# A change to a kernel

A Trainium2 kernel in raw Bass. Each change is traced through the code before it is run; then its result is given, and at the end why.

## The inputs

From the reference program:

~~~python
D_MODEL = 1024
BATCH = 1
SEQ = 512
DEPTH = 2
A_HEADS = 16
A_KV_HEADS = 4
A_HEAD_DIM = 64
A_REP = A_HEADS // A_KV_HEADS
IDX_HEADS = 8
IDX_DIM = 64
IDX_TOPK_MAX = 256
Q_BLOCK = 128
A_Q = A_HEADS * A_HEAD_DIM
A_KV = A_KV_HEADS * A_HEAD_DIM
A_IN = A_Q + 2 * A_KV + IDX_HEADS * IDX_DIM + IDX_DIM + IDX_HEADS
A_SPLITS = (A_Q, A_Q + A_KV, A_Q + 2 * A_KV, A_Q + 2 * A_KV + IDX_HEADS * IDX_DIM,
            A_Q + 2 * A_KV + IDX_HEADS * IDX_DIM + IDX_DIM)
B_HEADS = 4
B_DK = D_MODEL // 2 // B_HEADS
B_DV = D_MODEL // B_HEADS
B_GATE_RANK = 16
B_GATE_TAU = 16.0
B_CHUNK = 64
B_QK = B_HEADS * B_DK
B_V = B_HEADS * B_DV
B_IN = 2 * B_QK + 2 * B_V + B_GATE_RANK
B_SPLITS = (B_QK, 2 * B_QK, 2 * B_QK + B_V, 2 * B_QK + 2 * B_V)
D_FF = 4 * D_MODEL
ROPE_THETA = 500000.0
ROT_DIM = A_HEAD_DIM // 4
LN_EPS = 1e-5
RMS_EPS = 1e-6
DN_ALPHA = (2 * DEPTH) ** 0.25
DN_BETA = (8 * DEPTH) ** -0.25
N_A_LAYERS = (DEPTH + 1) // 2
N_B_LAYERS = DEPTH // 2
DEPTH_2 = 1
def setup_inputs(seed=0):
    out = dict(first_inputs(seed))
    for name, value in second_inputs(seed + 1).items():
        if name != "x":
            out[name + "_2"] = value
    return out
def setup_inputs(seed=0):
    import zlib
    import numpy as np
    out = dict(_drawn_inputs(seed))
    spreads = {}
    factors = {'b_b_a': 5.668,
     'b_g_norm': 8.0,
     'norm_mix_g_2': 8.0,
     'q_norm_g_2': 8.0,
     'k_norm_g_2': 8.0,
     'conv_b_2': 200.0,
     'mlstm_norm_g_2': 31.79,
     'norm_ffn_g_2': 11.503,
     'final_norm_g_2': 22.954}
    for name, (base, spread) in spreads.items():
        noise = np.random.default_rng([zlib.crc32(name.encode()), seed]).standard_normal(out[name].shape)
        drawn = base * np.exp(spread * noise) if base else spread * noise
        out[name] = jnp.asarray(drawn.astype(out[name].dtype))
    for name, factor in factors.items():
        out[name] = (out[name] * factor).astype(out[name].dtype)
    return out
~~~

## The kernel

This version passes the check below. Parts that the changes do not touch are left out, as marked.

~~~python
from contextlib import ExitStack
import numpy as np
import concourse.bass as bass
from concourse import mybir
F = mybir.dt.float32
R = mybir.dt.float32r
I32 = mybir.dt.int32
U8 = mybir.dt.uint8
ALU = mybir.AluOpType
ACT = mybir.ActivationFunctionType
AX = mybir.AxisListType.X
P = 128
T = 4
SEQ = 512
D = 1024
# ... lines 16 to 51 left out
    def up(self, *names):
        self.n += 1
        for name in names:
            self.value[name] = self.n
        return self.sem, 1
    def at(self, name):
        return self.sem, self.value.get(name, 0)
    def now(self):
        return self.sem, self.n
# ... lines 61 to 65 left out
    def wait_ge(self, sem, value):
        if value > self.seen.get(sem.name, 0):
            self.seen[sem.name] = value
            self.engine.wait_ge(sem, value)
class Count:
    def wait_ge(self, sem, value):
        return self
    def then_inc(self, sem, by):
        return self
# ... lines 75 to 81 left out
        self.of, self.read = {}, {}
        self.restart()
    def restart(self):
        self.order, self.user, self.before = list(range(8)), [None] * 8, {}
    def take(self, name, hold=False, among=range(8)):
        b = next(b for b in self.order if b in among)
        self.order.remove(b)
        if not hold:
            self.order.append(b)
        self.before[name], self.user[b], self.of[name] = self.user[b], name, b
        return b
# ... lines 93 to 101 left out
    def make(self, prepare):
        i = self.made
        self.made += 1
        self.prepared(i, prepare)
# ... lines 106 to 109 left out
    def take(self, prepare, look=1):
        i = self.used
        while i in self.ada_of:
            i += 1
        self.used = i + 1
        self.reach(prepare, look)
        return i
# ... lines 117 to 148 left out
def weight_plan(a_w_in, a_w_o, b_w_in, b_w_o, mlp_w_up, mlp_w_down, w_ada_2, w_in_2, w_out_2, w_gate_2, w_up_2, w_down_2):
    chunks, slot_of, ada_of, mixed, folds = [], {}, {}, [], {}
# ... lines 151 to 189 left out
        folds[key, d] = tuple(parts[i] for i in ((0, 2, 1, 3) if key == "m3" else (0, 1, 2, 3)))
# ... lines 191 to 240 left out
    for r0 in (0, 512):
        plan(w2, r0, 4, 512, 256)
        parts, nk, n = chunks[-1]
# ... lines 244 to 269 left out
def program(nc, x, positions, a_w_in, a_w_o, b_w_in, b_w_a2, b_b_a, b_g_norm, b_w_o, ln_mix_g, ln_mix_b,
# ... lines 271 to 274 left out
    with ctx:
# ... lines 276 to 291 left out
        stats = sb("stats", [P, T, 2, 6])
        mv = sb("mv", [P, T, 2])
# ... lines 294 to 297 left out
        root = sb("root", [P, 16])
        den = sb("den", [P, 2, 2, 2])
        posi = sb("posi", [P, T], I32)
        epsilon = sb("epsilon", [P, 2])
        sb("margin", [P, 56])
        gb = sb("gb", [P, 2048])
# ... lines 304 to 315 left out
        with nc.sbuf_tensor("A", [P, 13312], F) as A:
# ... lines 317 to 329 left out
        bank = [ctx.enter_context(nc.psum_tensor(f"bank{i}", [P, 512], F)) for i in range(8)]
        sums = nc.dram_tensor("sums", (12, 2, T, P), F, kind="Internal").ap()
        rows_m = nc.dram_tensor("rows_m", (2, 4, SEQ), F, kind="Internal").ap()
        s_gemm = Signal(sem("s_gemm"))
# ... lines 334 to 337 left out
        s_act = Signal(sem("s_act"))
        s_low = Signal(sem("s_low"))
        s_xlow = Signal(sem("s_xlow"))
        s_xhalf = Signal(sem("s_xhalf"))
        s_row = Signal(sem("s_row"))
        s_step = Signal(sem("s_step"))
# ... lines 344 to 357 left out
        signals = [s_gemm, s_turn, s_mm, s_high, s_xhigh, s_act, s_low, s_xlow, s_xhalf, s_row, s_step, s_plow, s_pool]
        G_WA2, G_M2, G_QK, G_FIN = 5, 9, 11, 12
        banks = Banks()
        chunks, slot_of, ada_of, mixed, folds = weight_plan(a_w_in, a_w_o, b_w_in, b_w_o, mlp_w_up, mlp_w_down, w_ada_2, w_in_2, w_out_2,
                                            w_gate_2, w_up_2, w_down_2)
        slots = [(wh[:, 0], wl[:, 0]), (wh[:, 1], wl[:, 1]), (wh2, wl2), (wh3, wl3), (wal[:, 0], wal[:, 1]), (wxh, wxl)]
        last_in, slot_before = {}, {}
        for i, slot in slot_of.items():
# ... lines 366 to 372 stand in the diff
        place = {i: m for m, i in enumerate(fetched)}
        for iX, iZ, iY, iW in folds.values():
            place[iY], place[iW] = place[iX], place[iZ]
        def raw_of(i):
            return raw[:, place[i] % NRAW, :]
        def landed(i):
            m = place[i]
            return s_raw[m % NRAW], 16 * sum(len(chunks[fetched[k]][0]) for k in range(m % NRAW, m + 1, NRAW))
        fold_of = {i: (kd, part) for kd, four in folds.items() for part, i in enumerate(four)}
# ... lines 382 to 384 left out
        def released(i):
            kd, part = fold_of.get(i, (0, None))
            if part == 0:
                return [low_of(folds[kd][2]), s_step.at(("fold", kd, 3))]
            return [low_of(folds[kd][3] if part == 1 else i)]
# ... lines 390 to 400 left out
        BADA, GNC, MNC = col(576, 48), col(624, 8), col(640, 4)
        BA, CC, GM, GF, CVB = col(0, 4), col(8, 8), col(16, 8), col(24, 8), col(72, 8)
        CW = col(32, 40).rearrange("p (w k) -> p w k", k=8)
        GB = col(80, 16)
        SH1, SC1, SH2, SC2 = col(96, 8), col(104, 8), col(112, 8), col(120, 8)
        GC1, GC2 = col(240, 8), col(248, 8)
        mod_cols = [SH1, SC1, GC1, SH2, SC2, GC2]
        LNC = {(n, i): col(256 + 16 * j + 8 * i, 8) for j, n in enumerate(("mg", "mb", "fg", "fb")) for i in range(2)}
        CS1, CS2 = col(128, 8), col(136, 8)
        ln_rs = small[:, 144:148]
        mrs = small[:, 632:636]
        cond = small[:, 232:240]
        rs = small[:, 216:232]
# ... lines 414 to 439 left out
        bias = A[:, 7168:9216].rearrange("p (t n) -> p t n", t=T)
        tmp = A[:, 9216:11264].rearrange("p (t n) -> p t n", t=T)
        kd = A[:, 11264:13312].rearrange("p (t n) -> p t n", t=T)
        kd1 = gb[:, 1536:2048].rearrange("p (t n) -> p t n", t=T)
        ikf = A[0:72, 11264:11776]
        picked = gb[:, 1024:1536]
# ... lines 446 to 494 left out
        def xn(t):
            return A[:, 4096 + (t % 2) * 1024:5120 + (t % 2) * 1024]
# ... lines 497 to 536 left out
        def tensor_program(pe):
# ... lines 538 to 542 left out
            def parts(i):
                nk, ncol = chunks[i][1:3]
                H, L = (v[:, 0:nk * ncol].rearrange("p (k n) -> p k n", k=nk) for v in slots[slot_of[i]])
                return H, L, nk, ncol
# ... lines 547 to 554 left out
            def gemm_tok(key, n, x_key, ticks=0, last_ticks=None, after=None, before=None, x_ready=None, among=ANY):
# ... lines 556 to 558 left out
                while k0 < 8:
# ... lines 560 to 563 left out
                    H, L, nk, ncol = parts(i)
                    assert ncol == n, (ncol, n)
                    for t in range(T):
# ... lines 567 to 572 left out
                        for k in range(nk):
                            kk = k0 + k
                            if k == nk // 2:
                                w.wait_ge(*low_of(i))
                            w.wait_ge(*s_xlow.at(x_ready(t, kk) if x_ready else (x_key, kk)))
# ... lines 578 to 581 left out
                        names = [(key, t)] if k0 + nk == 8 else []
# ... lines 583 to 585 left out
                        if k0 + nk == 8:
# ... lines 587 to 590 left out
                    k0 += nk
            def gemm_T(key, x_key, ticks=0, at_end=None):
                i = cur.take(skip)
                H, L, nk, ncol = parts(i)
                assert nk == 8
                n = min(P, ncol)
                w.wait_ge(*low_of(i))
                for j in range(max(1, ncol // P)):
# ... lines 599 to 601 left out
                    for k in range(8):
                        w.wait_ge(*s_xlow.at((x_key, k)))
# ... lines 604 to 613 left out
            def panel_row(key, hi, lo, k0, ready, nk, first, i, t, cs=(0, 1), amid=None):
                for c in cs:
                    H, L = parts(i[c])[0:2]
                    if first:
                        banks.take((key, t, c))
                        w.wait_ge(*banks.free((key, t, c), s_act.sem))
# ... lines 620 to 627 stand in the diff
                        pe.matmul(o, X, L[:, k, :], start=False, stop=False)
                        step = pe.matmul(o, Y, H[:, k, :], start=False, stop=k == nk - 1)
                    step.then_inc(*s_gemm.up((key, t, c), *([("chunk", i[c])] if t == T - 1 else [])))
                if not first:
                    for c in cs:
                        banks.drop((key, t, c))
            def turn_row(key, t, src, ready):
                for q in range(4):
                    name = (key, t // 2, q)
                    if t % 2 == 0:
                        banks.take(name, True)
                        w.wait_ge(*banks.free(name, s_act.sem))
                    w.wait_ge(*ready)
                    for k in (2 * q, 2 * q + 1):
                        o = (k % 2) * 256 + (t % 2) * P
                        step = pe.transpose(bank[banks.of[name]][:, o:o + P], src[:, k * P:(k + 1) * P], ident)
                    names = [name] if t % 2 else []
                    if q == 3:
                        names.append((key, "row", t))
                    if names:
                        step.then_inc(*s_turn.up(*names))
                if t % 2:
                    for q in range(4):
                        banks.drop((key, t // 2, q))
# ... lines 652 to 660 left out
            def cross(row_key, hi, lo, k0, k_ready, nk, first, x_key, groups, src, ready):
                i = [cur.take(skip, len(groups) + 1), cur.take(skip, 0)]
                def row(t):
                    panel_row(row_key, hi, lo, k0, k_ready, nk, first, i, t)
                def turned(t):
                    turn_row(x_key, t, src(t), ready(t))
# ... lines 667 to 674 left out
                for p in range(2):
                    cols = slice(256 * p, 256 * p + 256)
                    for key, i in taken if p == 0 else taken[2:] + taken[:2]:
# ... lines 678 to 684 left out
                        for k in range(8):
                            w.wait_ge(*s_xlow.at((x_key, p, k)))
# ... lines 687 to 699 left out
            def first_half(key, hi, lo, ready, look=1):
# ... lines 701 to 703 left out
                for c in range(2):
                    i = cur.take(skip, look if c else 1)
                    H, L, nk, ncol = parts(i)
# ... lines 707 to 717 left out
            def first_by_pairs(key, x_key, src, ready):
                i = [cur.take(skip), cur.take(skip, 2)]
                for p in range(2):
                    for c in range(2):
                        H, L, nk, ncol = parts(i[c])
# ... lines 723 to 755 left out
            def fold(key, d):
# ... lines 757 to 760 left out
                for s in ORDER[key]:
                    part, k0 = FACTORS[s]
                    H, L = parts(four[part])[0:2]
# ... lines 764 to 792 left out
            def down_first(key):
                for c in range(2):
                    i = cur.take(skip)
                    H, L, nk, ncol = parts(i)
# ... lines 797 to 818 left out
            def attend(key, bufs, PTs, qv, kv_, vv_, nheads, grp, causal, q_ready):
# ... lines 820 to 824 left out
                def scores(u):
# ... lines 826 to 833 left out
                    for p in range(2):
                        half = slice(64 * p, 64 * p + 64)
# ... lines 836 to 914 left out
            for t in range(1, T):
                n = P * (t + 1)
                for hh in range(8):
                    half = slice(64 * (hh % 2), 64 * (hh % 2) + 64)
# ... lines 919 to 941 left out
            def normed(x_key):
                return lambda t: s_act.at((x_key, "row", t))
# ... lines 944 to 1033 left out
                gemm_tok(("v", n), 512, "x2", 2)
            def turned_y(t):
                if t > 1:
                    turn_row("y", t - 2, gv[:, t - 2], s_step.at(("y", t - 2)))
            gemm_tok(("r", 0), 512, "x2", 3)
            gemm_tok(("r", 1), 512, "x2", 3, 0, turned_y)
# ... lines 1040 to 1048 stand in the diff
                          amid=turn_first if t == T - 1 else None)
                ada_turn()
            i = [cur.take(skip), cur.take(skip)]
            def queries(t, q, amid=None, at=6):
                if q == 0:
                    banks.take(("q2", t), True)
                    w.wait_ge(*banks.free(("q2", t), s_act.sem))
                b = banks.of["q2", t]
                H, L = parts(i[q])[0:2]
                w.wait_ge(*low_of(i[q]))
                for k in range(4 * q, 4 * q + 4):
                    if k == at and amid is not None:
                        turn_alone("x4", amid, xn(amid), s_act.at(("xn", amid)))
                    w.wait_ge(*s_xlow.at(("x4", 0 if t < 2 else t, k)))
# ... lines 1063 to 1112 left out
            gemm_tok("k2", 272, "x4", 1)
            for n in range(2):
                gemm_T(("conv", n), "x4", 1)
            gemm_tok("og", 512, "x4", 1)
            for n in range(2, 4):
                gemm_T(("conv", n), "x4", 1)
            gemm_tok("v2", 512, "x4", 1, among=range(4, 8))
# ... lines 1120 to 1129 left out
                    w.wait_ge(*banks.free(("S", m, t), s_act.sem))
# ... lines 1131 to 1165 left out
            def first_column(c, i):
                for t in range(T):
                    banks.take(("o3", t, c), True)
                H, L, nk, ncol = parts(i)
# ... lines 1170 to 1208 left out
            for t, c in CORNERS:
# ... lines 1210 to 1212 left out
                for k in range(6):
# ... lines 1214 to 1216 left out
                    H, L = (v[:, k, c * 512:c * 512 + 512] if k < 2 else v[:, k - 2, :] for v in parts(j)[0:2])
# ... lines 1218 to 1223 left out
        def scalar_program(act):
# ... lines 1225 to 1255 left out
            def gemm_tok(key, n, evict, ticks=0, last_ticks=None, first=None, after=None):
                k0 = 0
                while k0 < 8:
# ... lines 1259 to 1261 left out
                    nk = chunks[cur.take(high)][1]
# ... lines 1263 to 1271 left out
                    k0 += nk
# ... lines 1273 to 1283 left out
            def scaled(dst, ps, gain, shift, k, signal, name):
                if shift is None:
                    act.activation(dst, ps, ACT.Copy, scale=gain[:, k:k + 1]).then_inc(*signal.up(name))
                else:
                    act.activation(dst, ps, ACT.Identity, bias=shift[:, k:k + 1], scale=gain[:, k:k + 1]).then_inc(*signal.up(name))
            def half(x_key, p, gain, shift, ks=range(8)):
                for k in ks:
                    name, n = ((x_key, p, k // 2), 2) if p < 2 else ((x_key, "alone", p, k // 4), 4)
                    m = SEQ // n
                    w.wait_ge(*s_turn.at(name))
                    ps = bank[banks.of[name]][:, (k % n) * m:(k % n) * m + m]
                    if k > 3:
                        w.wait_ge(*s_xlow.at((x_key, p, k - 4)))
                    elif p:
                        w.wait_ge(*s_xlow.at((x_key, 0 if p < 3 else 2, k + 4)))
                    scaled(quarter[k % 4][:, 0:m], ps, gain, shift, k, s_act, (x_key, p, k))
                    if k % 2:
                        banks.read[name] = s_act.at((x_key, p, k))
                    else:
                        scaled(xh[:, k, span(p)], ps, gain, shift, k, s_xhigh, (x_key, p, k))
            def cross(x_key, gain, shift, n_groups, roots=False):
# ... lines 1305 to 1309 left out
                def row(t):
                    if roots:
                        ln_root(x_key, t)
                    w.wait_ge(*s_row.at((x_key, "mrs", t)))
                    act.activation(h[:, t, :], h[:, t, :], ACT.Identity, bias=mrs[:, t:t + 1],
                                   scale=ln_rs[:, t:t + 1]).then_inc(*s_act.up((x_key, "row", t)))
# ... lines 1316 to 1318 left out
                half(x_key, 0, gain, shift)
                row(3)
                half(x_key, 1, gain, shift)
                if roots:
                    w.wait_ge(*s_step.at("epsilon"))
                    act.activation(root[:, 9:10], epsilon[:, 0:1], ACT.Exp).then_inc(*s_act.up("exps " + x_key))
                for _ in range(n_groups):
                    cur.take(high)
            def ln_row(key, t):
                w.wait_ge(*s_row.at((key, "mrs", t)))
                act.activation(h[:, t, :], h[:, t, :], ACT.Identity, bias=mrs[:, t:t + 1],
                               scale=ln_rs[:, t:t + 1]).then_inc(*s_act.up((key, "row", t)))
            def copy_to(name, dst, ps, scale=1.0):
                act.activation(dst, ps, ACT.Copy, scale=scale).then_inc(*s_act.up(name))
                banks.read[name] = s_act.at(name)
            def rms_sum(key, t, junk, x_key=None):
                w.wait_ge(*s_row.at((key, "h", t)))
                w.wait_ge(*s_act.now())
                if x_key and t > 1:
                    w.wait_ge(*s_turn.at((x_key, "row", t - 2)))
                act.activation(junk, h[:, t, :], ACT.Square, accum_out=ssq[:, t, 0:1]).then_inc(*s_act.up((key, "sq", t)))
                w.wait_ge(*s_act.now())
                act.activation(root[:, t:t + 1], ssq[:, t, 0:1], ACT.Sqrt, bias=epsilon[:, 0:1],
                               scale=1.0 / D).then_inc(*s_act.up((key, "rt", t)))
# ... lines 1343 to 1348 stand in the diff
            def rms_row(key, t, dst):
                w.wait_ge(*s_row.at((key, "root", t)))
                w.wait_ge(*s_act.at((key, "sq", t)))
                act.activation(dst(t), h[:, t, :], ACT.Copy, scale=ln_rs[:, t:t + 1]).then_inc(*s_act.up((dst_name[key], t)))
            def high_of(key, d, s):
                f, i = OPERANDS[s]
# ... lines 1355 to 1362 left out
            def mlp(key):
                def relu(n, q, j):
                    i = 2 * q + j
                    w.wait_ge(*s_gemm.at(((key, "up", n, q), j)))
                    if n == 1:
                        w.wait_ge(*s_xlow.at((key, "u4", 0, i)))
                    elif n > 1:
                        w.wait_ge(*s_xlow.at((key, "U", n - 1, P3 if q else P5)))
# ... lines 1371 to 1373 left out
                    act.activation(rb[:, i, :], rb[:, i, :], ACT.Square).then_inc(*s_act.up((key, "square", n, i)))
# ... lines 1375 to 1393 left out
                for n in range(2, 8):
                    d = n - 1
                    iX, iZ, iY, iW = folds[key, d]
# ... lines 1397 to 1428 left out
            def attend(key, bufs, PTs, nheads, causal, highs, pl_free, pt_free):
# ... lines 1430 to 1433 left out
                for u in range(N + lag + DIVIDED[key] + 2):
                    if u < N:
                        j, t = u // T, u % T
                        for i in (2 * u, 2 * u + 1):
# ... lines 1438 to 1440 left out
                            act.activation(pb, pb, ACT.Exp, bias=nmx[:, hd, t:t + 1], scale=-1.0,
                                           accum_out=sm[:, hd, t:t + 1]).then_inc(*s_act.up((key, "exp", i)))
# ... lines 1443 to 1487 left out
            for t in range(1, T):
                n = P * (t + 1)
                for hh in range(8):
# ... lines 1491 to 1493 left out
                    act.activation(rel[n_rel % 4][:, 0:n], bank[banks.of["index", t, hh]][:, 0:n], ACT.Relu,
                                   scale=0.125).then_inc(*s_act.up(("index", t, hh)))
# ... lines 1496 to 1554 left out
            def decays(c):
# ... lines 1556 to 1560 left out
                act.activation(QE, bb[:, :, c * P:(c + 1) * P], ACT.Exp, scale=0.0625).then_inc(*s_act.up(("qe", c)))
# ... lines 1562 to 1564 left out
                act.activation(KD, KD, ACT.Exp, scale=0.0625).then_inc(*s_act.up(("kd", c)))
                act.activation(ebl[:, c, :].unsqueeze(2), bb[:, :, c * P + 127:c * P + 128], ACT.Exp,
                               scale=0.0625).then_inc(*s_act.up(("ebl", c)))
# ... lines 1568 to 1570 left out
            def chunks_of_gla():
# ... lines 1572 to 1575 left out
                for c in range(4):
                    for f in range(2):
# ... lines 1578 to 1582 left out
                        for q in (2 * f, 2 * f + 1):
# ... lines 1584 to 1587 left out
                            act.activation(sqj, dst, ACT.Square, accum_out=ssq[:, c, q:q + 1]).then_inc(*s_act.up(("gsq", c, q)))
# ... lines 1589 to 1607 left out
            for n in range(2):
                def evict_r(t, ps):
# ... lines 1610 to 1614 left out
                    if t == 2:
                        half("y", 0, GNC, None)
                gemm_tok(("r", n), 512, evict_r, 3, 0 if n else None, silu_in if n else None)
            cur.take(high)
            half("y", 1, GNC, None)
            cur.take(high, 2)
            cross("x3", LNC["mg", 1], LNC["mb", 1], 2)
            mlp("m2")
            cur.take(high, 3)
            cur.take(high, 0)
# ... lines 1625 to 1641 stand in the diff
            rms_row("m2", 3, xn)
            half("x4", 3, CS1, SH1)
            for t in range(T):
                if t % 2 == 0:
                    cur.take(high)
                w.wait_ge(*s_gemm.at(("q2", t)))
# ... lines 1648 to 1656 left out
            def gate_columns(d):
# ... lines 1658 to 1660 left out
                act.activation(ecol[:, d, :, :], bank[b][:, 16:32].rearrange("p (t h) -> p t h", t=T), ACT.Exp,
                               scale=-1.0).then_inc(*s_act.up(("ecol", d)))
                banks.read["gc", d] = s_act.at(("ecol", d))
            heads = attend("B", PB2, PTs, 8, False, uh[:, 0], s_gemm.at((("m2", "down", 7), T - 1, 1)), s_gemm.at(("v2", T - 1)))
# ... lines 1665 to 1670 left out
            def small_jobs():
                for step in range(32):
                    if step == 0:
                        w.wait_ge(*s_act.at(("q2", T - 1)))
                        act.activation(tm2[:, :, :], tm[:, :, :], ACT.Square).then_inc(*s_act.up("sq q"))
                    if step == 8:
                        w.wait_ge(*s_act.at(("k2", T - 1)))
                        act.activation(sq_k, kd2[:, :, :], ACT.Square).then_inc(*s_act.up("sq k"))
# ... lines 1679 to 1681 left out
                        act.activation(g2_[:, :, :], g2_[:, :, :], ACT.Exp, scale=-1.0).then_inc(*s_act.up("g exp"))
# ... lines 1683 to 1706 left out
            def evict_c(n, j, ps):
# ... lines 1708 to 1715 left out
                act.activation(mqk[:, i, :], pad[:, 0:512], ACT.Identity, bias=CVB[:, i:i + 1],
                               scale=CW[:, 0, i:i + 1]).then_inc(*s_act.up(("tap", i)))
# ... lines 1718 to 1733 left out
            def memory():
                def decay(m, t):
# ... lines 1736 to 1742 left out
                    act.activation(Db[n % 3][:, 0:o1 - o0], Mb[m % 4][:, o0:o1], ACT.Exp, bias=acol[:, d, t, hh:hh + 1],
                                   scale=-1.0).then_inc(*s_act.up(("Db", m, t)))
# ... lines 1745 to 1753 left out
                def squares(m, tt):
                    hh = MEM[m][0]
                    for t in (2 * tt, 2 * tt + 1):
                        w.wait_ge(*s_step.at(("hm", m, t)))
                        w.wait_ge(*s_act.now())
                        act.activation(sqj[:, 128:256], ym[:, t, hh * P:(hh + 1) * P], ACT.Square,
                                       accum_out=ssq[:, t, hh:hh + 1]).then_inc(*s_act.up(("hsq", t, hh)))
# ... lines 1761 to 1789 left out
            for j in range(4):
                w.wait_ge(*s_turn.at(("ymT", j)))
                act.activation(uh[:, 1, j, :], bank[banks.of["ymT", j]][:, :], ACT.Copy,
                               scale=MNC[:, j:j + 1]).then_inc(*s_xhigh.up(("ymT", j)))
# ... lines 1794 to 1887 left out
            for t, c in CORNERS:
# ... lines 1889 to 1892 left out
                act.activation(A[:, 12288:12800], h[:, t, c * 512:(c + 1) * 512], ACT.Square,
                               accum_out=ssq[:, t, c:c + 1]).then_inc(*s_act.up(("m3", "sq", t, c)))
                if c:
                    w.wait_ge(*s_row.at(("m3", "part", t)))
                    w.wait_ge(*s_act.now())
                    act.activation(root[:, t:t + 1], ssq[:, t, 1:2], ACT.Sqrt, bias=root[:, 12 + t:13 + t],
                                   scale=1.0 / D).then_inc(*s_act.up(("m3", "rt", t)))
# ... lines 1900 to 1903 left out
        def vector_program(dve):
# ... lines 1905 to 1907 left out
            def low(i):
                if i in pool_low:
                    return
                if i == 0:
                    w.wait_ge(s_first, 16)
                else:
                    w.wait_ge(*landed(i))
                if i in ada_of:
                    r, kt = ada_of[i] // 8, ada_of[i] % 8
                    rw = raw_of(i)
                    if kt == 0:
                        w.wait_ge(*(s_mm.at(("ada", r - 1)) if r else s_mm.at(("A", "o", 7, 1))))
                        if r == 2:
                            w.wait_ge(*s_turn.at(("y", "row", T - 1)))
                        w.wait_ge(*s_step.at("cond"))
                        step = dve.tensor_scalar(acc, rw, cond[:, 0:1], None, ALU.mult)
                    else:
                        w.wait_ge(*s_low.at(("ada", r, kt - 1)))
                        step = dve.scalar_tensor_tensor(acc, rw, cond[:, kt:kt + 1], acc, ALU.mult, ALU.add)
                    step.then_inc(*s_low.up(i, ("ada", r, kt), ("ada", r)))
                    return
                n = chunks[i][1] * chunks[i][2]
                H, L = slots[slot_of[i]]
                if i == 0:
                    c = slice(0, n // 2)
                    w.wait_ge(*s_high.at("first"))
                    dve.tensor_tensor(L[:, c], raw[:, 0, c], H[:, c].bitcast(F), ALU.subtract).then_inc(*s_low.up("first"))
                    c = slice(n // 2, n)
                    w.wait_ge(*s_high.at(i))
                    dve.tensor_tensor(L[:, c], raw[:, 0, c], H[:, c].bitcast(F), ALU.subtract).then_inc(*s_low.up(i))
                    return
                w.wait_ge(*s_high.at(i))
                dve.tensor_tensor(L[:, 0:n], raw_of(i)[:, 0:n], H[:, 0:n].bitcast(F), ALU.subtract).then_inc(*s_low.up(i))
# ... lines 1941 to 1963 left out
            def split(x_key, p, k):
                X, m = xh[:, k, span(p)], quarter[k % 4][:, 0:256 if p < 2 else P]
                w.wait_ge(*s_act.at((x_key, p, k)))
                if k % 2:
                    dve.tensor_copy(X, m).then_inc(*s_xhalf.up((x_key, p, k)))
                    w.wait_ge(*s_xhalf.at((x_key, p, k)))
                else:
                    w.wait_ge(*s_xhigh.at((x_key, p, k)))
                dve.tensor_tensor(xl[:, k, span(p)], m, X.bitcast(F), ALU.subtract).then_inc(*s_xlow.up((x_key, p, k), (x_key, k)))
            def row_column(row_key, t, c, evict):
                name = (row_key, t, c)
                w.wait_ge(*s_gemm.at(name))
                evict(t, c, bank[banks.of[name]][:, :], name)
                w.wait_ge(*s_row.now())
                dve.bn_stats(stats[:, t, c, :], h[:, t, c * 512:(c + 1) * 512]).then_inc(*s_row.up())
# ... lines 1979 to 2048 left out
            def refined(dst, src, scale, eps, c0, name, ready):
                yy, aa, hv, r = rsy[:, c0:c0 + 1], rsa[:, c0:c0 + 1], rsh[:, c0:c0 + 1], root[:, c0 - 32:c0 - 31]
                dve.tensor_scalar(hv, src, -0.5 * scale, -0.5 * eps, ALU.mult, ALU.add).then_inc(*s_row.up())
                w.wait_ge(*ready)
                dve.reciprocal(yy, r).then_inc(*s_row.up())
                w.wait_ge(*s_row.now())
                dve.scalar_tensor_tensor(aa, yy, yy, hv, ALU.mult, ALU.mult).then_inc(*s_row.up())
                w.wait_ge(*s_row.now())
                dve.scalar_tensor_tensor(dst, aa, 1.5, yy, ALU.add, ALU.mult).then_inc(*s_row.up(name))
# ... lines 2058 to 2069 left out
            def rms_root(key, t):
                w.wait_ge(*s_act.at((key, "sq", t)))
                refined(ln_rs[:, t:t + 1], ssq[:, t, 0:1], 1.0 / D, 1e-6, 32 + t, (key, "root", t), s_act.at((key, "rt", t)))
# ... lines 2073 to 2089 left out
            def add_down(key, n):
                def evict(t, c, ps, name):
                    hv = h[:, t, c * 512:(c + 1) * 512]
                    w.wait_ge(*s_row.at(((key, "down", n - 1), t, c)))
                    dve.tensor_tensor(hv, hv, ps, ALU.add).then_inc(*s_row.up(name))
                    banks.read[name] = s_row.at(name)
                return evict
# ... lines 2097 to 2133 left out
                    dve.tensor_tensor(hv, hv, ps, ALU.add).then_inc(*s_row.up(name, ((key, "down", 6), t, c)))
                    last[t, c] = name
                def added(d, s):
                    t0, c = TO[s]
                    for r in range(2):
                        name, where = (key, "Q", d, s, r), sum_of(key, d, s, r)
                        w.wait_ge(*s_gemm.at((key, "P", d, s, r)))
                        into(t0 + r, c, bank[banks.of[where]][:, :], name)
                        if s in (P2, P7, P3):
                            banks.read[where] = s_row.at(name)
# ... lines 2144 to 2154 left out
                    dve.tensor_tensor(hv, hv, h[:, t, 0:512], op).then_inc(*s_row.up(name, ((key, "down", 6), t, 1)))
# ... lines 2156 to 2228 left out
                def last_sums():
                    lasting(P5, 2, 1, True)
# ... lines 2231 to 2363 left out
            dve.tensor_copy(bias[:, 0, 0:P], CB).then_inc(*s_step.up(("bias", 0)))
# ... lines 2365 to 2381 left out
                    dve.tensor_scalar(s_, w_, -1e38, -BIG, ALU.is_gt, ALU.mult).then_inc(*s_step.up(("bias", t)))
# ... lines 2383 to 2394 left out
            last_sums = mlp("m1", "x1", 2)
# ... lines 2396 to 2453 left out
            def decays(c):
# ... lines 2455 to 2460 left out
                if c < 3:
                    dve.tensor_tensor(KD, bl.broadcast_to([P, 4, P]), bb[:, :, cs], ALU.subtract).then_inc(*s_step.up(("kdiff", c)))
# ... lines 2463 to 2470 left out
            def chunks_of_gla():
# ... lines 2472 to 2475 left out
                for c in range(4):
# ... lines 2477 to 2500 left out
                    rsqrt(rs[:, 4 * c:4 * c + 4], ssq[:, c, :], 4, 1.0 / 256, 1e-6, 4 * c, ("grs", c), s_step)
# ... lines 2502 to 2515 left out
            for t in range(T):
                gated(t, 0)
                gated(t, 1)
                if t == 2:
                    for k in range(8):
                        split("y", 0, k)
            cur.take(low)
            for k in range(8):
                split("y", 1, k)
            cur.take(low, 2)
# ... lines 2526 to 2577 stand in the diff
            normed(3)
            for k in range(2, 6):
                split("x4", 2, k)
            rms_root("m2", 3)
            for k in range(6, 8):
                split("x4", 2, k)
            for k in range(8):
                split("x4", 3, k)
            def norm_rope(name, x4, w4, nh, gain, tab, col_of):
# ... lines 2587 to 2597 left out
                w.wait_ge(*s_act.at("sq " + name))
# ... lines 2599 to 2602 left out
                for t in range(T):
                    yield
                    rcv = ct[:, t * 64:t * 64 + 64].unsqueeze(1).broadcast_to([P, nh, 64])
                    xv = x4[:, t].rearrange("p g (r a k) -> p g r a k", r=2, a=2)
# ... lines 2607 to 2611 left out
                    dve.tensor_tensor(x4[:, t], x4[:, t], rcv, ALU.mult).then_inc(*s_step.up())
                    w.wait_ge(*s_step.now())
                    dve.tensor_tensor(x4[:, t], x4[:, t], w4[:, t], ALU.add).then_inc(*s_step.up(("roped " + name, t)))
# ... lines 2615 to 2617 left out
                else:
                    yield
                    rsb = col_of.rearrange("p (t g) -> p t g", t=T).unsqueeze(3).broadcast_to([P, T, nh, 64])
                    dve.tensor_tensor(x4, x4, rsb, ALU.mult).then_inc(*s_step.up("rope " + name))
            cur.take(low)
            cur.take(low)
            def gates(d):
# ... lines 2625 to 2634 left out
                dve.tensor_tensor(ir, ir, fr, ALU.subtract).then_inc(*s_step.up())
# ... lines 2636 to 2693 left out
            def low_half(i, q):
                n = chunks[i][1] * chunks[i][2]
                H, L = slots[slot_of[i]]
# ... lines 2697 to 2769 left out
            def evict_w(t, c, ps, name):
                hv = h[:, t, c * 512:(c + 1) * 512]
# ... lines 2772 to 2806 left out
            def finish4(t):
                yy, aa, hv = rsy[:, 32 + t:33 + t], rsa[:, 32 + t:33 + t], rsh[:, 32 + t:33 + t]
# ... lines 2809 to 2834 left out
            def added(d, s):
                t0, c = TO[s]
                for t in (t0, t0 + 1):
                    name, where = ("m3", "Q", d, s, t - t0), sum_of("m3", d, s, t - t0)
                    ps = bank[banks.of[where]][:, :]
                    w.wait_ge(*s_gemm.at(("m3", "P", d, s, t - t0)))
                    if (t, c) in last:
                        w.wait_ge(*s_row.at(last[t, c]))
                        dve.tensor_tensor(fv(t, c), fv(t, c), ps, ALU.add).then_inc(*s_row.up(name))
                    else:
                        dve.tensor_copy(fv(t, c), ps).then_inc(*s_row.up(name))
                    last[t, c] = name
                    if s in (P2, P7, P3):
                        banks.read[where] = s_row.at(name)
# ... lines 2849 to 2857 left out
            def gated(t, c):
                hv = h[:, t, c * 512:(c + 1) * 512]
# ... lines 2860 to 2950 left out
            for t, c in CORNERS:
                name = (("m3", "down", LASTF), t, c)
                hv = h[:, t, c * 512:(c + 1) * 512]
# ... lines 2954 to 2969 left out
        def gpsimd_program(pool):
# ... lines 2971 to 2981 left out
            def load_two(g_, b_):
                pool.dma_start(gb[:, 0:D], g_.partition_broadcast(P)).then_inc(s_gb, 16)
                pool.dma_start(gb[:, D:2 * D], b_.partition_broadcast(P)).then_inc(s_gb, 16)
            def low(i):
                n = chunks[i][1] * chunks[i][2]
                H, L = slots[slot_of[i]]
                w.wait_ge(*landed(i))
                w.wait_ge(*s_high.at(i))
                pool.tensor_tensor(L[:, 0:n], raw_of(i)[:, 0:n], H[:, 0:n].bitcast(F), ALU.subtract).then_inc(*s_plow.up(i))
            def hidden_sums(key, d):
                w.wait_ge(*s_xlow.at((key, "U", d, P1)))
                pool.tensor_tensor(quad(0, 0), quad(0, 0), quad(0, 1), ALU.subtract).then_inc(*s_pool.up((key, "S", d, P7)))
                w.wait_ge(*s_pool.at((key, "S", d, P7)))
                pool.tensor_tensor(quad(0, 1), quad(0, 1), quad(1, 1), ALU.add).then_inc(*s_pool.up((key, "S", d, P5)))
                w.wait_ge(*s_xlow.at((key, "U", d, P4)))
                w.wait_ge(*s_xlow.at((key, "U", d, P2)))
                w.wait_ge(*s_pool.at((key, "S", d, P5)))
                pool.tensor_tensor(quad(1, 1), quad(1, 1), quad(0, 0), ALU.subtract).then_inc(*s_pool.up((key, "S", d, P6)))
                w.wait_ge(*s_pool.at((key, "S", d, P6)))
                pool.tensor_tensor(quad(1, 0), quad(1, 0), quad(1, 1), ALU.subtract).then_inc(*s_pool.up((key, "S", d, P3)))
# ... lines 3002 to 3018 left out
                pool.tensor_tensor(pl[:, j], pl[:, j], inv[j % 3], ALU.mult).then_inc(*s_pool.up(("A", "div", j)))
# ... lines 3020 to 3025 left out
            w.wait_ge(*s_gemm.at((("m1", "down", 7), T - 1, 1)))
            pool.dma_start(wa2, b_w_a2[0]).then_inc(s_gb, 16)
            for i, (c, n) in enumerate(UNITS):
# ... lines 3029 to 3038 left out
                pool.tensor_tensor(w_[:, :, :, 1, :], bv[:, :, :, 1, :], ref, ALU.subtract).then_inc(*s_pool.up())
                pool.tensor_tensor(w_[:, :, :, 0, :], ref, bv[:, :, :, 0, :], ALU.subtract).then_inc(*s_pool.up(("lv", i)))
            for t in range(T):
                w.wait_ge(*s_step.at(("y", t)))
            w.wait_ge(*s_mm.at(("go", 3, 1)))
            load_two(ln_mix_g[1], ln_mix_b[1])
            w.wait_ge(*s_row.at(("x3", "h", T - 1)))
# ... lines 3046 to 3051 stand in the diff
            def heads():
                for u in range(8 * T // 2 + LAG + DIVIDED["B"] + 2):
                    g = u - LAG - DIVIDED["B"]
                    if g >= 0 and g % T == T - 1 and g < 8 * T // 2:
                        j = g // T
                        w.wait_ge(*s_act.at(("B", "un", j)))
# ... lines 3058 to 3060 left out
            def memory():
                def masked(m):
# ... lines 3063 to 3066 left out
                    pool.tensor_tensor(Dd[m % 2], acol[:, d, :, hh].unsqueeze(2).broadcast_to([P, T, P]),
                                       Mb[m % 4].rearrange("p (t q) -> p t q", t=T), ALU.subtract).then_inc(*s_pool.up(("own", m)))
                    w.wait_ge(*s_pool.at(("own", m)))
                    pool.affine_select(Dd[m % 2], Dd[m % 2], [[0, T], [1 - 2 * d, P]], ALU.is_ge, -BIG, 0, 2 * d - 1).then_inc(*s_pool.up(("D", m)))
# ... lines 3071 to 3090 left out
        def sync_program(sp):
            w = Waits(sp)
            def fetch(i):
                srcs, nk, ncol = chunks[i]
                src = srcs[0][0]
                dst = raw_of(i)[:, 0:nk * ncol].rearrange("p (k n) -> p k n", k=nk)
                if i == 0:
                    sp.dma_start(dst[:, 0:nk // 2], src[:, 0:nk // 2]).then_inc(s_first, 16)
                    sp.dma_start(dst[:, nk // 2:], src[:, nk // 2:]).then_inc(s_raw[0], 16)
# ... lines 3100 to 3207 left out
~~~

## The check

Each version is built for the chip and then run in the instruction-level simulator with its race detector on. The run must end, and the outputs must be finite and agree with the reference within bounds. A version can fail by a data race, a semaphore race, a deadlock, NaN or inf, wrong values, a read of memory that it has not written, or a refusal by the build. The simulator fills memory that was never written with NaN and refuses most reads of bytes that still belong to an earlier tile.

## Change 1, to the kernel above

~~~diff
--- before.py
+++ after.py
@@ -366,7 +366,8 @@
             slot_before[i] = last_in.get(slot)
             last_in[slot] = i
         lent = {i: key for i0, key in zip(mixed, ("o1", "o2", "o3")) for i in (i0 + 2, i0 + 3)}
-        pool_low = (5, 6, 7, 8, 9)
+        behind_m2 = folds["m2", 6][3] + 4
+        pool_low = (5, 6, 7, 8, 9, behind_m2)
         def low_of(i):
             return (s_plow if i in pool_low else s_low).at(i)
         fetched = [i for i, chunk in enumerate(chunks) if chunk[0]]
@@ -620,8 +621,8 @@
                     o = bank[banks.of[key, t, c]][:, :]
                     w.wait_ge(*low_of(i[c]))
                     for k in range(nk):
-                        if amid and (c, k) == (1, nk // 2):
-                            amid()
+                        if amid and k == nk // 2:
+                            amid(c)
                         w.wait_ge(*ready(k0 + k))
                         X, Y = hi[:, k0 + k, t * P:(t + 1) * P], lo[:, k0 + k, t * P:(t + 1) * P]
                         pe.matmul(o, X, H[:, k, :], start=first and k == 0, stop=False)
@@ -1040,9 +1041,8 @@
             first_by_pairs("o2", "y", lambda t: gv[:, t], lambda t: s_step.at(("y", t)))
             cross("o2", xh, xl, 4, lambda k: s_xlow.at(("y", k)), 4, False, "x3", [("m2", "up", 0, 0), ("m2", "up", 0, 1)], rows, normed("x3"))
             mlp("m2", "x3")
-            def turn_first():
-                for t in range(2):
-                    turn_row("x4", t, xn(t), s_act.at(("xn", t)))
+            def turn_first(t):
+                turn_row("x4", t, xn(t), s_act.at(("xn", t)))
             i = [cur.take(skip, 3), cur.take(skip, 0)]
             for t in range(T):
                 panel_row(("m2", "down", 7), uh[:, 0], ul[:, 0], 0, lambda f: s_xlow.at(("m2", "u", 7)), 4, True, i, t,
@@ -1343,6 +1343,15 @@
             def ln_root(x_key, t):
                 w.wait_ge(*s_row.at((x_key, "mv", t)))
                 act.activation(root[:, 4 + t:5 + t], mv[:, t, 1:2], ACT.Sqrt, bias=epsilon[:, 1:2]).then_inc(*s_act.up((x_key, "rt", t)))
+            def squares_root(t):
+                w.wait_ge(*s_row.at(("x4", "mean", t)))
+                w.wait_ge(*s_xlow.at(("m2", "u", 7)))
+                w.wait_ge(*s_act.now())
+                act.activation(A[:, 0:1024], h[:, t, :], ACT.Square, bias=mv[:, t, 0:1],
+                               accum_out=mv[:, t, 1:2]).then_inc(*s_act.up(("x4", "sq", t)))
+                w.wait_ge(*s_act.now())
+                act.activation(root[:, 4 + t:5 + t], mv[:, t, 1:2], ACT.Sqrt, bias=epsilon[:, 1:2],
+                               scale=1.0 / D).then_inc(*s_act.up(("x4", "rt", t)))
             def roots_next(key):
                 w.wait_ge(*s_step.at("epsilon"))
                 act.activation(root[:, 8:9], epsilon[:, 0:1], ACT.Sqrt).then_inc(*s_act.up(key))
@@ -1625,17 +1634,17 @@
             ada_copy()
             roots_next("roots m2")
             for t in range(2):
-                ln_root("x4", t)
-                rms_sum("m2", t, xn(t), "x4")
+                squares_root(t)
                 if t:
                     rms_row("m2", 0, xn)
-                    rms_row("m2", 1, xn)
-            ln_root("x4", 2)
+                rms_sum("m2", t, xn(t), "x4")
+            rms_row("m2", 1, xn)
             half("x4", 0, CS1, SH1, range(4))
+            squares_root(2)
+            half("x4", 0, CS1, SH1, range(4, 8))
             rms_sum("m2", 2, xn(2), "x4")
-            half("x4", 0, CS1, SH1, range(4, 8))
             rms_row("m2", 2, xn)
-            ln_root("x4", 3)
+            squares_root(3)
             half("x4", 2, CS1, SH1, range(4))
             rms_sum("m2", 3, xn(3), "x4")
             half("x4", 2, CS1, SH1, range(4, 8))
@@ -2526,52 +2535,58 @@
             cross("o2", "x3", 2, residual(lambda t: s_row.at(("x2", "h", t))))
             def added(t, cs=(0, 1)):
                 for c in cs:
-                    row_column(("m2", "down", 7), t, c, add_down("m2", 7))
+                    name, hv = (("m2", "down", 7), t, c), h[:, t, c * 512:(c + 1) * 512]
+                    w.wait_ge(*s_gemm.at(name))
+                    w.wait_ge(*s_row.at((("m2", "down", 6), t, c)))
+                    dve.tensor_tensor_reduce(hv, hv, bank[banks.of[name]][:, :], 1.0, 0.0, ALU.add, ALU.add,
+                                             stats[:, t, c, 0:1]).then_inc(*s_row.up(name))
+                    banks.read[name] = s_row.at(name)
+            centre = A[:, 1024:2048]
             def centred(t):
-                hv = h[:, t, :]
                 w.wait_ge(*s_row.now())
-                dve.bn_aggr(mv[:, t, :], stats[:, t, :, :].rearrange("p a b -> p (a b)")).then_inc(*s_row.up(("x4", "mv", t)))
+                dve.tensor_scalar(mv[:, t, 0:1], stats[:, t, 0, 0:1], stats[:, t, 1, 0:1], -1.0 / D, ALU.add,
+                                  ALU.mult).then_inc(*s_row.up(("x4", "mean", t)))
                 w.wait_ge(s_gb, 16 * G_M2)
                 w.wait_ge(*s_row.now())
-                dve.scalar_tensor_tensor(hv, hv, mv[:, t, 0:1], gb[:, 0:D], ALU.subtract, ALU.mult).then_inc(*s_row.up())
+                dve.scalar_tensor_tensor(centre, h[:, t, :], mv[:, t, 0:1], gb[:, 0:D], ALU.add, ALU.mult).then_inc(*s_row.up())
             def normed(t):
-                hv = h[:, t, :]
-                refined(ln_rs[:, t:t + 1], mv[:, t, 1:2], 1.0, 1e-5, 36 + t, ("x4", "rs", t), s_act.at(("x4", "rt", t)))
+                refined(ln_rs[:, t:t + 1], mv[:, t, 1:2], 1.0 / D, 1e-5, 36 + t, ("x4", "rs", t), s_act.at(("x4", "rt", t)))
                 w.wait_ge(*s_row.now())
-                dve.scalar_tensor_tensor(hv, hv, ln_rs[:, t:t + 1], gb[:, D:2 * D], ALU.mult, ALU.add).then_inc(*s_row.up(("m2", "h", t)))
+                dve.scalar_tensor_tensor(h[:, t, :], centre, ln_rs[:, t:t + 1], gb[:, D:2 * D], ALU.mult, ALU.add).then_inc(
+                    *s_row.up(("m2", "h", t)))
             last_sums = mlp("m2", "x3", 7)
-            cur.take(low, 2)
+            cur.take(low, 1)
             cur.take(low, 0)
+            last_sums()
+            added(0)
+            centred(0)
             w.wait_ge(*s_step.at(("mod", 0)))
             dve.tensor_scalar(CS1, SC1, 1.0, None, ALU.add).then_inc(*s_step.up())
-            w.wait_ge(*s_step.now())
-            dve.tensor_tensor(CS1, CS1, GM, ALU.mult).then_inc(*s_step.up("cs1"))
-            added(0)
-            centred(0)
-            normed(0)
-            last_sums()
             ada_sum()
             w.wait_ge(*s_step.at(("mod", 2)))
             dve.tensor_scalar(CS2, SC2, 1.0, None, ALU.add).then_inc(*s_step.up())
             w.wait_ge(*s_step.now())
+            dve.tensor_tensor(CS1, CS1, GM, ALU.mult).then_inc(*s_step.up("cs1"))
             dve.tensor_tensor(CS2, CS2, GF, ALU.mult).then_inc(*s_step.up("cs2"))
+            normed(0)
             added(1)
             centred(1)
+            rms_root("m2", 0)
             normed(1)
-            rms_root("m2", 0)
+            added(2, (0,))
             rms_root("m2", 1)
-            added(2)
+            cur.make(low)
+            cur.make(low)
+            added(2, (1,))
             centred(2)
             for k in range(4):
                 split("x4", 0, k)
+            added(3, (0,))
             normed(2)
-            cur.make(low)
-            for k in range(4, 6):
+            for k in range(4, 8):
                 split("x4", 0, k)
             rms_root("m2", 2)
-            for k in range(6, 8):
-                split("x4", 0, k)
-            added(3)
+            added(3, (1,))
             centred(3)
             for k in range(2):
                 split("x4", 2, k)
@@ -3046,6 +3061,7 @@
             load_two(ln_mlp_g[1], ln_mlp_b[1])
             for d in range(1, 7):
                 hidden_sums("m2", d)
+            low(behind_m2)
             w.wait_ge(*s_act.at(("m2", "sq", T - 1)))
             pool.dma_start(gqn, q_norm_g_2[0].partition_broadcast(P)).then_inc(s_gb, 16)
             pool.dma_start(gkn, k_norm_g_2[0].partition_broadcast(P)).then_inc(s_gb, 16)
~~~

### Trace

1. The diff, in order.
- `pool_low` gains `behind_m2 = folds["m2", 6][3] + 4`. Its low half moves to GpSimd and `s_plow`.
- `panel_row` calls `amid(c)` at `k == nk // 2` for both columns. `turn_first(t)` turns one row per call.
- New ScalarE `squares_root(t)`: writes `A[:, 0:1024]`, `mv[:, t, 1:2]` and `root[:, 4 + t]`, and signals `("x4","sq",t)` and `("x4","rt",t)` on `s_act`.
- The ScalarE order around `rms_sum`, `rms_row` and `half` changes.
- VectorE `added` uses `tensor_tensor_reduce` into `stats[:, t, c, 0:1]`. `centred` forms minus the mean in `mv[:, t, 0:1]` and writes `centre = A[:, 1024:2048]`. `normed` reads `mv[:, t, 1:2]` with scale 1/D. The order of `low`, `added`, `rms_root`, `split` and `cs1` changes.
- GpSimd calls `low(behind_m2)` after `hidden_sums`.

2. GpSimd low half. `low` waits `landed(i)` and `s_high.at(i)`, then subtracts and signals `s_plow.up(i)`. VectorE's `low` returns when `i in pool_low`, and readers go through `low_of`, which picks `s_plow`. `released` also uses `low_of`. All operands are in SBUF, which GpSimd may touch. Does it hang behind later work? It stands before the wait on `("m2","sq",T - 1)`. The slot's earlier readers are guarded on the high-half side, in lines left out.

3. Transposes inside the last panel, t = 3, nk = 4: at c = 0, k = 2, `turn_row("x4", 0)` takes four held banks. At c = 1, k = 2, it fills their second halves and drops them. Row 0 waits for `("xn", 0)`. That `rms_row` follows `squares_root(1)`, which needs `added(1)` and so panel 1, issued before panel 3. Row 1 needs `rms_root("m2", 1)`, which stands after `added(2, (0,))`, so panel 2 suffices. The increment of (3, 0) comes after row 0's turn, and `added(3, (0,))` stands after everything that turn needs. No cycle here.

4. `added`, t = 0, c = 0. One input is SBUF `h` and one is PSUM, so the limit of one PSUM tensor input is kept. It waits on the gemm and on `("m2","down",6)` for the same t and c. The sum goes to `stats[:, 0, 0, 0:1]`. `centred` waits `s_row.now()` and adds the two column sums times -1/1024, giving minus the mean. Both words are written for each t before that read: t = 2 and t = 3 have their columns split, but `centred` comes after both. The second `s_row.now()` closes the read of `mv[:, t, 0:1]`.

5. `squares_root(0)`. It waits `("x4","mean",0)`, so bias = -mean is ready. Square(h - mean) accumulates in `mv[:, 0, 1:2]`; after `s_act.now()` the root uses scale 1/D plus epsilon, which is the variance root. VectorE's `scalar_tensor_tensor` into `centre` only reads `h` at the same time, so the two reads do not conflict. `normed` rewrites `h` only after the `rt` wait inside `refined`, and `rt` follows the completed `sq`. That overwrite closes.

6. `centre` is a single buffer. Order on VectorE: centred(0), normed(0), centred(1), normed(1), centred(2), normed(2), centred(3), normed(3). Each `centred` waits `s_row.now()` after the previous normed's `s_row.up`, so reuse is ordered. The other tenants of `A[:, 0:2048]` are in lines left out, so this is left unjudged.

7. Who writes `mv[:, t, 1:2]`, and who waits for it? Formerly `bn_aggr` on VectorE wrote it, and the `s_row.now()` in `centred` ordered it before `normed`. Now ScalarE's `accum_out` writes it. `normed` calls `refined(..., mv[:, t, 1:2], 1.0 / D, ..., s_act.at(("x4", "rt", t)))`. The body of `refined` opens with `dve.tensor_scalar(hv, src, -0.5 * scale, -0.5 * eps, ...)`, and only then comes `w.wait_ge(*ready)`. So the read of `src` comes before the wait on `rt`. `rms_root` covers the same shape with its own `w.wait_ge(*s_act.at((key, "sq", t)))` first; `normed` has no such line.

8. Could an earlier VectorE wait on `s_act` cover it? Trip t = 1 is printed whole: `added(1)`, `centred(1)`, `rms_root("m2", 0)`, `normed(1)`. `added` waits `s_gemm` and `s_row`; `centred` waits `s_row` and `s_gb`; `rms_root("m2", 0)` waits `s_act` for `("m2","sq",0)` and `("m2","rt",0)`. ScalarE's order is `squares_root(0)`, `rms_sum("m2", 0)`, `squares_root(1)`. If `("x4","sq",0)` is value n, then `rt` is n+1, `("m2","sq",0)` is n+2, `("m2","rt",0)` is n+3 and `("x4","sq",1)` is n+4. VectorE has waited only for n+3, so the read of `mv[:, 1, 1:2]` and the write at n+4 are unordered.

9. Could ordering run the other way, with the writer behind the reader? `squares_root(1)` waits `("x4","mean",1)`, `s_xlow` for `("m2","u",7)` and its own `s_act`. All of these precede the `tensor_scalar` in `refined`, so neither direction is ordered. The Trainium skill's architecture overview says engines run in parallel and synchronise only through semaphores.

10. Other trips. t = 0: `ada_sum` is partly hidden, but `("x4","sq",0)` follows `ada_copy()` on ScalarE and no printed wait names it. t = 2: after `centred(2)`, the `split("x4", 0, k)` waits for k up to 3 reach only increments issued before `squares_root(2)`, so that read is open too. `squares_root(3)` likewise follows `half("x4", 0, ..., range(4, 8))`. Stale bytes there would also spoil the half-variance used in refinement, giving wrong values, but that depends on timing.

11. Remaining reorderings: `CS1 * GM` now stands after `s_step.now()`, which covers both adds, and `CS2` shares it. This closes.

12. Forecast: the build should go through, and no cycle was found. What the race detector should meet first is the unordered pair on `mv[:, t, 1:2]`: ScalarE's `accum_out` write against VectorE's first instruction in `refined`. The missing edge is in the program itself and holds on every schedule. Wrong values would be its later consequence.

Verdict before the run: it fails with a data race (chance of passing: 4 in 100).

### Result

The version failed with a data race.

~~~text
RaceCondition: Single-core race (core 0)
READ(mv) without proper synchronization with prior op WRITE(mv) which is Activation instruction #763, but this READ is only synchronized with Activation instructions through #759.
Prior Instruction I-11124 : ACT Activation wait:S[s_act]>=493 out=[dt.float32@A_set:[[13312, 128], [1, 1024]], dt.float32@mv_set+1:[[8, 128], [1, 1]]] in=[dt.float32@h_set:[[4096, 128], [1, 1024]], dt.float32@mv_set:[[8, 128], [1, 1]], 1, 0] func=ActivationFunctionType.Square  update:S[s_act]++1
Current Instruction I-14590 : DVE TensorScalarPtr out=[dt.float32@rsh_set+36:[[64, 128], [1, 1]]] in=[dt.float32@mv_set+1:[[8, 128], [1, 1]], -0.00048828125, -0.000005] op0=AluOpType.mult reverse0=False op1=AluOpType.add reverse1=False apply_transpose=False is_tensor_scalar_addr=False is_scalar_tensor_tensor=False is_tensor_tensor_scan=False negate_second_output=False  update:S[s_row]++1
~~~

## Trying a fix

Step 7 found this. `rsh_set+36` makes I-14590 the opening `tensor_scalar` of `normed(0)`, reading `mv_set+1`; VectorE has waited for ScalarE only through #759, while `squares_root(0)` writes it as #763. The one place covering all four trips is `normed`, before `refined`.

~~~diff
--- before.py
+++ after.py
@@ -2551,4 +2551,5 @@
                 dve.scalar_tensor_tensor(centre, h[:, t, :], mv[:, t, 0:1], gb[:, 0:D], ALU.add, ALU.mult).then_inc(*s_row.up())
             def normed(t):
+                w.wait_ge(*s_act.at(("x4", "sq", t)))
                 refined(ln_rs[:, t:t + 1], mv[:, t, 1:2], 1.0 / D, 1e-5, 36 + t, ("x4", "rs", t), s_act.at(("x4", "rt", t)))
                 w.wait_ge(*s_row.now())
~~~

The wait puts each read of `mv[:, t, 1:2]` behind the completed `accum_out` write. It adds no cycle: `refined` already waits for the later `rt`, and its `tensor_scalar` releases nothing that `squares_root` awaits. No count or space changes. The risk is a second fault behind the first: the tenants of `A[:, 0:2048]` and the slot of `behind_m2` stand in left-out lines. A pass is still likelier than not. Chance of passing: 80 in 100.

The patched version passed the check.

The run confirms that the added wait orders the read; the patched version was not run on a chip. It cures the fault and keeps the whole change. At t = 3 the wait adds no order, since `split("x4", 2, k)` already waited past that write. "The one place covering all four trips" is false: moving `w.wait_ge(*ready)` above the first `tensor_scalar` in `refined` would cover them too, though for its other callers as well.

## Why change 1 failed

The deciding rule, from the Trainium skill's architecture overview, is that engines run in parallel and synchronise only through semaphores. Before the change `bn_aggr` on VectorE wrote the variance, and the second `s_row.now()` in `centred` stood before the read. A chip could take a stale value into `hv` and spoil `ln_rs`; the harm is not run.

The trace in hindsight. The forecast was right. Step 7 decided it, and step 8's count for t = 1 holds.

Step 10 is false for t = 3: "`squares_root(3)` likewise follows". VectorE runs `split("x4", 2, k)` for k = 0 and 1 before `normed(3)`, and ScalarE issues `half("x4", 2, CS1, SH1, range(4))` after `squares_root(3)`. The wait on `("x4", 2, 0)` therefore covers `("x4","sq",3)`, and that read is ordered. Trips 1 and 2 are open on the printed lines.

Step 10's t = 0 rested on the partly hidden `ada_sum`; the message settles it. Steps 2 and 6 left the slot and the tenants of `A` to hidden lines; the patched version passed, so the check found no fault there.

To carry over. When a change moves the writer of a helper's operand to another engine, check that a wait that covers the new write stands before the helper's first read of that operand: a `ready` argument may be waited on only after that read. Test each trip separately, since a later wait in the loop may cover some of them.
